# A change to a kernel

A Trainium2 kernel in raw Bass. Each change is traced through the code before it is run; then its result is given, and at the end why.

## The inputs

From the reference program:

~~~python
D_MODEL = 2048
BATCH = 1
SEQ = 256
DEPTH = 1
CHUNK = 64
EPS = 1e-6
GMLP_BLOCK = 128
GMLP_WIDTH = D_MODEL // 2
GMLP_GROUPS = 8
GMLP_GROUP_DIM = GMLP_WIDTH // GMLP_GROUPS
HEAD_DIM = 64
N_Q_HEADS = 16
N_KV_HEADS = 4
GQA_GROUP = N_Q_HEADS // N_KV_HEADS
WINDOW = 128
WINDOW_CHUNKS = WINDOW // CHUNK
Q_WIDTH = N_Q_HEADS * HEAD_DIM
KV_WIDTH = N_KV_HEADS * HEAD_DIM
N_BUCKETS = 32
MAX_DISTANCE = 128
D_FF = 4 * D_MODEL
CONV_WIDTH = 3
OFF_U = 0
OFF_V = OFF_U + GMLP_WIDTH
OFF_Q = OFF_V + GMLP_WIDTH
OFF_K = OFF_Q + Q_WIDTH
OFF_KV = OFF_K + KV_WIDTH
OFF_GA = OFF_KV + KV_WIDTH
OFF_GB = OFF_GA + D_MODEL
IN_COLS = OFF_GB + D_MODEL
kernel_name = "hybrid_gmlp_swa_sink_block"
_drawn_inputs = setup_inputs
def setup_inputs(seed: int = 0) -> dict:
    key = jax.random.key(seed)
    ks = jax.random.split(key, 20)
    f32 = jnp.float32
    nrm = lambda k, shp, sc: jax.random.normal(k, shp, f32) * sc
    return {
        "x": nrm(ks[0], (BATCH, SEQ, D_MODEL), 1.0),
        "ln_pre_mix": 1.0 + nrm(ks[1], (D_MODEL,), 0.05),
        "w_in": nrm(ks[2], (D_MODEL, IN_COLS), D_MODEL ** -0.5),
        "ln_v_g": 1.0 + nrm(ks[3], (GMLP_WIDTH,), 0.05),
        "ln_v_b": nrm(ks[4], (GMLP_WIDTH,), 0.02),
        "w_spatial": nrm(ks[5], (GMLP_GROUPS, GMLP_BLOCK, GMLP_BLOCK), GMLP_BLOCK ** -0.5),
        "b_spatial": 1.0 + nrm(ks[6], (GMLP_GROUPS, GMLP_BLOCK), 0.1),
        "rel_bias": nrm(ks[7], (N_BUCKETS, N_Q_HEADS), 0.2),
        "sinks": nrm(ks[8], (N_Q_HEADS,), 0.5),
        "w_a_out": nrm(ks[9], (GMLP_WIDTH, D_MODEL), GMLP_WIDTH ** -0.5),
        "w_b_out": nrm(ks[10], (Q_WIDTH, D_MODEL), Q_WIDTH ** -0.5),
        "w_o": nrm(ks[11], (D_MODEL, D_MODEL), D_MODEL ** -0.5),
        "ln_post_mix": 1.0 + nrm(ks[12], (D_MODEL,), 0.05),
        "ln_pre_ffn": 1.0 + nrm(ks[13], (D_MODEL,), 0.05),
        "w_up": nrm(ks[14], (D_MODEL, 2 * D_FF), D_MODEL ** -0.5),
        "conv_w": nrm(ks[15], (CONV_WIDTH, 2 * D_FF), CONV_WIDTH ** -0.5),
        "w_down": nrm(ks[16], (D_FF, D_MODEL), D_FF ** -0.5),
        "ln_post_ffn": 1.0 + nrm(ks[17], (D_MODEL,), 0.05),
    }
def setup_inputs(seed=0):
    import zlib
    import numpy as np
    out = dict(_drawn_inputs(seed))
    spreads = {}
    factors = {'ln_v_b': 5.617, 'sinks': 8.0}
    for name, (base, spread) in spreads.items():
        noise = np.random.default_rng([zlib.crc32(name.encode()), seed]).standard_normal(out[name].shape)
        drawn = base * np.exp(spread * noise) if base else spread * noise
        out[name] = __import__('jax').numpy.asarray(drawn.astype(out[name].dtype))
    for name, factor in factors.items():
        out[name] = (out[name] * factor).astype(out[name].dtype)
    return out
~~~

## The kernel

This version passes the check below. Parts that the changes do not touch are left out, as marked.

~~~python
import math
from contextlib import ExitStack
import concourse.bass as bass
from concourse import mybir
ALU = mybir.AluOpType
ACT = mybir.ActivationFunctionType
AX = mybir.AxisListType
F32 = mybir.dt.float32
F32R = mybir.dt.float32r
P = 128
S = 256
T = S // P
D = 2048
# ... lines 14 to 24 left out
FF = 4 * D
EPS = 1e-6
OFF_V = GW
OFF_Q = 2 * GW
OFF_GA = OFF_Q + QW + 2 * KVW
REL = 192
UNIT = 2048
HALF = UNIT // 2
RAW = 4
RING = 4
# ... lines 35 to 40 stand in the diff
N_GATE = N_U + 2 * 2 * GW // GC
N_Y = N_GATE + 2 * 2 * 2 * D // GC
N_WO = N_Y + 2 * 2 * D // GC
N_UP = N_WO + 2 * KD
N_DOWN = N_UP + 2 * 2 * 2 * FF // GC
N_END = N_DOWN + 2 * FF // P
G_QKV = 0
# ... lines 48 to 51 left out
G_END = G_UP + 2 * FF // GC
XPIECES = ((0, 1), (1, 2), (2, 3), (3, 4), (4, 8), (8, 16))
def block_program(nc, x, x_t, pre_gains, w_in, ln_v_g, ln_v_b, w_spatial, b_spatial, rel_bias, sinks, w_a_out, w_b_out,
                  w_o, ln_post_mix, w_up, conv_w, w_down, ln_post_ffn, bucket_onehot, out):
# ... lines 56 to 58 left out
    token_forms = nc.dram_tensor("token_forms", (STORED, P, 12 * P), F32, kind="Internal").ap()
# ... lines 60 to 62 left out
    with ExitStack() as ctx:
# ... lines 64 to 67 left out
        raw = sb("raw", [P, RAW, UNIT])
# ... lines 69 to 79 left out
        convw = sb("convw", [P, 3, 2 * FF // P])
# ... lines 81 to 87 left out
        arena = sb("arena", [P, 24640])
        def region(at, *shape):
            size = math.prod(shape)
            v = arena[:, at:at + size]
            names = "abc"[:len(shape)]
            if len(shape) > 1:
                v = v.rearrange(f"p ({' '.join(names)}) -> p {' '.join(names)}", **dict(zip(names, shape)))
            return v
# ... lines 96 to 122 left out
        junk_mix = region(13696, 2 * T, SW)
# ... lines 124 to 130 left out
        ffT = region(4096, FF // P, S)
# ... lines 132 to 136 left out
        yn = [region(20480, T, SW), region(4096, T, SW)]
        forms = actT[:].rearrange("p k a s -> p (k a s)")
        B1, B2, BT, BLK = 0, 512, 1536, 512
        b_hi, b_lo = forms[:, 0:7 * BLK], forms[:, 7 * BLK:14 * BLK]
        s_hi, s_lo = forms[:, 7168:7680], forms[:, 7680:8192]
        a_hi, a_lo = a_parts[:, 0, :], a_parts[:, 1, :]
        staged_forms = xs[:].rearrange("p r a s -> p (r a s)")
        st_x_hi, st_x_lo = (staged_forms[:, i * 512:(i + 1) * 512].rearrange("p (k s) -> p k s", k=2) for i in (0, 1))
# ... lines 145 to 150 stand in the diff
            return unit.sweep.src[:, unit.k:unit.k + 2, :].rearrange("p k s -> p (k s)")[:, P:4 * P]
        def part_of_actT(k):
            return actT[:, k:k + 2, :, :].rearrange("p k a s -> p (k a s)")
        EARLY = 2
        early_hi = [part_of_actT(8 + 4 * h) for h in range(EARLY)]
        early_lo = [part_of_actT(10 + 4 * h) for h in range(EARLY)]
        ps = ctx.enter_context(nc.psum_tensor("ps", [P, 8, 512], F32))
        raw_landed = [sem(f"raw_landed{i}") for i in range(RAW)]
# ... lines 159 to 165 left out
        small = {k: sem(f"{k}_landed") for k in ("relb", "onehot", "gains", "convw", "ws", "sink", "bsp",
                                                 "lnvg", "lnvb", "gain", "gain2")}
# ... lines 168 to 172 left out
        lo_ready = sem("lo_ready")
# ... lines 174 to 225 left out
        form_summed = sem("form_summed")
        form_hi = sem("form_hi")
# ... lines 228 to 245 left out
        WARM, WARM_OUT = 28, 29
        ROOT, RECIP = 32, 64
        MAX, TOP, SHIFT, SINKEXP, SUM, DEN, RDEN = range(7)
        ATT = (10, 9)
        SHIFTED = (6, 5)
        XC = 512
# ... lines 252 to 260 stand in the diff
                self.left = range(sevens[-1] + 1, units)
                self.done = (behind.done if behind else []) + [start + 2 * u + j + 1 for u in range(units)
# ... lines 263 to 272 stand in the diff
                self.sweep = sweep
                self.k = 2 * u
                self.before = sweep.start + 2 * u
                self.slot = u % RAW
                self.landed = 16 * (self.before // 2 // RAW + 1)
                sevens = [x for x in sweep.sevens if x < u]
                self.forms = FORMS[sweep.index] + len(sevens)
                self.place = sweep.place + 2 * (u - len(sevens))
                self.freed = sweep.start + 2 * (sevens[-1] + 1 if sevens else 0)
                self.seven = u in sweep.sevens
                self.first = u == sweep.sevens[0]
                self.last = u == sweep.sevens[-1]
                self.early_sums = self.first or self.seven and u - 2 not in sweep.sevens
            def free_at(self, j):
                place = self.place + j
                return self.sweep.done[place - RING] if place >= RING else self.sweep.ring_start + place - RING + 1
        WO_SUMS, WO_HALVES, DOWN_SUMS, DOWN_HI, DOWN_LO = SUMS * FORMS[1], HALVES_HI * FORMS[1], 3, 4, 3
# ... lines 290 to 303 stand in the diff
        YS = 3
        def head_at(i):
            return i // REP * REP + i % 2 * 2 + i % REP // 2
        def att_base(kv, n):
            return kv * sum(ATT) + n * ATT[0]
        block = ctx.enter_context(nc.Block())
        @block.sync
        def _(sp):
            def load(m, slot, src):
                if not (isinstance(m, int) and m == 0):
                    sp.wait_ge(lo_ready, 8 * m + (2 * slot - 6))
                dst = raw[:, slot, :].rearrange("p (k c) -> p k c", k=src.shape[1])
                sp.dma_start(dst, src).then_inc(raw_landed[slot], 16)
            def load_x(i):
                k0, k1 = XPIECES[i]
                sp.dma_start(xT[:, k0:k1, :], x_t[:, k0:k1, :]).then_inc(x_landed[i], 16)
            def units_a(m, w, c0, c1):
                for s in range(RAW):
                    load(m, s, w[:, s % 2 * 8:s % 2 * 8 + 8, bass.ds((c0, c1)[s // 2], GC)])
            def units_b(m, w, i, c0):
                for s in range(RAW):
                    load(m, s, w[:, bass.ds(8 * i + 2 * s, 2), c0:c0 + SW])
            load_x(0)
            for c in range(2):
                sp.dma_start(raw[:, 0, c * 512:(c + 1) * 512], w_in[:, 0, OFF_V + c * 512:OFF_V + (c + 1) * 512])\
                  .then_inc(first_half_landed[c], 16)
            load_x(1)
            for c, landed in enumerate((second_half_landed, raw_landed[0])):
                sp.dma_start(raw[:, 0, HALF + c * 512:HALF + (c + 1) * 512],
                             w_in[:, 1, OFF_V + c * 512:OFF_V + (c + 1) * 512]).then_inc(landed, 16)
            for k, landed in ((2, third_half_landed), (3, raw_landed[1])):
                load_x(k)
                sp.dma_start(raw[:, 1, k % 2 * HALF:(k % 2 + 1) * HALF], w_in[:, k, OFF_V:OFF_V + SW]).then_inc(landed, 16)
            load_x(4)
            for s in (2, 3):
                load(0, s, w_in[:, 2 * s:2 * s + 2, OFF_V:OFF_V + SW])
            load_x(5)
            for s in range(RAW):
                load(1, s, w_in[:, 8 + 2 * s:10 + 2 * s, OFF_V:OFF_V + SW])
                if s == 1:
                    sp.dma_start(xn, x.rearrange("(t p) d -> p t d", p=P)).then_inc(x_rows_landed, 16)
            sp.dma_start(relb[:], rel_bias).then_inc(small["relb"], 16)
            sp.dma_start(onehot[:], bucket_onehot).then_inc(small["onehot"], 16)
            sp.dma_start(sink_nat[:], sinks.partition_broadcast(P)).then_inc(small["sink"], 16)
            sp.dma_start(wsT, w_spatial).then_inc(small["ws"], 16)
            sp.dma_start(convw[:], conv_w).then_inc(small["convw"], 16)
            sp.dma_start(lnvg, ln_v_g.partition_broadcast(P)).then_inc(small["lnvg"], 16)
            sp.dma_start(lnvb, ln_v_b.partition_broadcast(P)).then_inc(small["lnvb"], 16)
            sp.dma_start(bsp, b_spatial.partition_broadcast(P)).then_inc(small["bsp"], 16)
            for base, turns, off in ((N_QKV // 8, (QW + 2 * KVW) // (2 * GC), OFF_Q),
                                     (N_U // 8, GW // (2 * GC), 0), (N_GATE // 8, 2 * D // (2 * GC), OFF_GA)):
                with sp.Fori(0, turns) as i:
                    units_a(i + base, w_in, i * (2 * GC) + off, i * (2 * GC) + (off + GC))
            with sp.Fori(0, D // (2 * GC)) as i:
                for s in range(RAW):
                    load(i + N_Y // 8, s, (w_a_out, w_b_out)[s % 2][:, :, bass.ds(i * (2 * GC) + s // 2 * GC, GC)])
            for sweep in range(2):
                for i in range(KD // 8):
                    units_b(N_WO // 8 + sweep * (KD // 8) + i, w_o, i, sweep * SW)
            for s in range(RAW):
                sp.wait_ge(lo_ready, N_UP + 2 * s - 6)
                both = w_up[:, 4 * s:4 * s + 4, :].rearrange("p k (g c) -> p g k c", g=2)[:, :, :, 0:GC]
                sp.dma_start(raw[:, s, :].rearrange("p (g k c) -> p g k c", g=2, k=4), both).then_inc(raw_landed[s], 16)
            def store_token_forms(u):
                sp.wait_ge(tokens_lo, u + 1)
                sp.dma_start(token_forms[bass.ds(u, 1), :, :].rearrange("o p c -> p (o c)"), staged_forms[:, 4 * P:16 * P].bitcast(F32))\
                  .then_inc(token_forms_stored, 16)
            for i in (1, 2):
                units_a(i + N_UP // 8, w_up, i * GC, i * GC + FF)
            with sp.Fori(3, FF // GC) as i:
                for s in range(RAW):
                    if s == 3:
                        store_token_forms(i - 3)
                    load(i + N_UP // 8, s, w_up[:, s % 2 * 8:s % 2 * 8 + 8, bass.ds(i * GC + s // 2 * FF, GC)])
            def load_token_forms(unit):
                parts = token_forms[unit.k // 2, :, :]
                if unit.seven:
                    if unit.part_landed > 16:
                        sp.wait_ge(half_used, unit.part_free)
                    sp.dma_start(s_parts[:, unit.part, :].bitcast(F32), parts[:, P:12 * P]).then_inc(s_parts_landed[unit.part], 16)
                else:
                    sp.wait_ge(half_used, unit.free_at(1))
                    sp.dma_start(xs[:, 2 * unit.pair:2 * unit.pair + 2, 1, :].bitcast(F32),
                                 parts[:, 0:4 * P].rearrange("p (k s) -> p k s", k=2)).then_inc(x_lo_landed[unit.pair], 16)
            for sweep in (down0, down1):
                for u in range(sweep.units):
                    unit = DownUnit(sweep, u)
                    sp.wait_ge(lo_ready, unit.before - 6)
                    sp.dma_start(raw[:, unit.slot, :].rearrange("p (k c) -> p k c", k=2),
                                 w_down[:, unit.k:unit.k + 2, (sweep.index - 1) * SW:sweep.index * SW])\
# ... lines 394 to 403 stand in the diff
                sp.dma_start(out[t * P:(t + 1) * P, c0:c1], x1[:, t, c0:c1]).then_inc(out_stored, 16)
            sp.wait_ge(out_stored, 16 * len(pieces))
        @block.gpsimd
        def _(pool):
            pool.memset(stat[:, WARM:WARM + 1], 1.0).then_inc(warm_set, 1)
            pool.memset(ident[:], 0.0).then_inc(pool_done, 1)
# ... lines 410 to 417 left out
            pool.wait_ge(small["ws"], 16)
            pool.memset(wsT[CHUNK:P, :, 0:CHUNK], 0.0).then_inc(pool_done, 1)
        @block.scalar
        def _(act):
            def split(m, h, fresh=False, free=None):
# ... lines 423 to 426 left out
                if not fresh:
                    act.wait_ge(half_used, 8 * m + (h - RING + 1 if free is None else free))
                act.activation(w_hi[:, h % RING, :], raw[:, h // 2, h % 2 * HALF:(h % 2 + 1) * HALF], ACT.Copy)\
                   .then_inc(hi_ready, 1)
            def split_xs(m, h, src, free=None):
                act.wait_ge(half_used, 8 * m + (h - RING + 1 if free is None else free))
                act.activation(xs[:, h % RING, 0, :], src, ACT.Copy)
# ... lines 434 to 444 left out
            def split_rows(which, before, quarter):
                for k in range(4 * quarter, 4 * quarter + 4):
                    act.wait_ge(tr_done, before + k + 1)
# ... lines 448 to 452 left out
            def split_first_rows(which, before, t):
                tokens = slice(t * P, (t + 1) * P)
                for k in range(4):
                    act.wait_ge(tr_done, before + 4 * t + k + 1)
                    act.activation(actT[:, k, 0, tokens], ps[:, 4 + k, tokens], ACT.Copy, scale=gvec[:, which, k:k + 1])\
                       .then_inc(hi_split, 1)
            def square(src, junk, col, done_sem=None):
                act.activation(junk, src, ACT.Square, accum_out=stat[:, col:col + 1]).then_inc(sq_done, 1)
            def root(col, t, before):
                act.wait_ge(ms_done, before + t + 1)
# ... lines 463 to 466 left out
            act.dma_start(gvec[:], pre_gains).then_inc(small["gains"], 16)
# ... lines 468 to 476 left out
            act.wait_ge(small["gains"], 16)
# ... lines 478 to 480 left out
            for h, k in ((4, 4), (5, None), (6, 6), (7, None)):
                if k is not None:
# ... lines 483 to 485 left out
            for h, k in ((0, 8), (1, 10), (2, 12), (3, 14), (4, None), (5, None), (6, None), (7, None)):
                if k is not None:
# ... lines 488 to 546 left out
            act.wait_ge(small["sink"], 16)
# ... lines 548 to 635 left out
            def round_sums(unit):
                n = SUMS * unit.forms
                sums = unit.sweep.sums
                act.wait_ge(form_summed, n + 2)
                act.activation(b_hi[:, BT:BT + 2 * BLK], sums[:, 0, :], ACT.Copy).then_inc(form_hi, 1)
                act.wait_ge(form_summed, n + 6)
                act.activation(s_hi[:, 0:3 * P], unit.sweep.s123, ACT.Copy)
                act.activation(s_hi[:, 3 * P:4 * P], unit.sweep.s4, ACT.Copy).then_inc(form_hi, 1)
                act.wait_ge(form_summed, n + 7)
                act.activation(b_hi[:, BT + 2 * BLK:BT + 4 * BLK], sums[:, 1, :], ACT.Copy).then_inc(hi_ready, 2)
            def b_half(unit, j):
                slot = (unit.place + j) % RING
                act.wait_ge(half_used, unit.free_at(j))
                act.activation(xs[:, slot, 0, :], unit.sweep.src[:, unit.k + j, :], ACT.Copy)
# ... lines 650 to 656 stand in the diff
                act.activation(b_hi[:, BT + 2 * BLK:BT + 4 * BLK], sums[:, 1, :], ACT.Copy).then_inc(hi_ready, 2)
            def middle(sweep):
                for u in sweep.middle:
                    unit = Unit(sweep, u)
                    if unit.seven:
                        round_given(unit)
                        if sweep is wo_sweep:
                            round_sums(unit)
                        else:
                            round_block_sums(DownUnit(sweep, u))
# ... lines 667 to 669 left out
            def copy_p1(sweep):
                act.wait_ge(half_used, sweep.sevens_done)
                act.activation(sweep.sums[:, 1, 0:BLK], ps[:, sweep.p_bank, :], ACT.Copy).then_inc(u_copied, 1)
# ... lines 673 to 675 left out
            act.dma_start(gain, ln_post_mix.partition_broadcast(P)).then_inc(small["gain"], 16)
            for h in range(2 * WO_SEVENS[0]):
                b_half(Unit(wo_sweep, h // 2), h % 2)
# ... lines 679 to 684 left out
            for h in range(wo_sweep.left[0] * 2, KD):
                if h == KD - 1:
                    copy_p1(wo_sweep)
                b_half(Unit(wo_sweep, h // 2), h % 2)
# ... lines 689 to 708 left out
            square(ps[:, 3, :], junk_mix[:, T + 1, 512:SW], LAST_SQ[0])
# ... lines 710 to 732 left out
            def round_tokens(it, first):
# ... lines 734 to 736 left out
                act.activation(st_x_hi, ffT[:, bass.ds(2 * it - 4, 2), :], ACT.Copy).then_inc(tokens_hi, 1)
# ... lines 738 to 752 left out
            with act.Fori(3, FF // GC) as it:
                up_turn(it)
            def round_u():
                act.activation(ident_r, ident[:], ACT.Copy)
                act.wait_ge(u_summed, 12)
                for t in range(T):
# ... lines 759 to 778 stand in the diff
                        act.wait_ge(c_summed, T + t + 1)
                        square(yn[0][:, t, :], actT[:, 2 * t:2 * t + 2, :, :], SWEEP_FFN + t)
            act.wait_ge(sq_done, 6 * T + 1)
            middle(down1)
            for h in range(down1.left[0] * 2, FF // P):
                if h == FF // P - 2:
                    copy_p1(down1)
                b_half(Unit(down1, h // 2), h % 2)
                if h == FF // P - 2:
# ... lines 788 to 797 left out
        def _(dve):
            def split(m, h, shifted=True):
                dve.wait_ge(hi_ready, 8 * m + (h + 1))
                lo = w_lo_shifted[h % RING] if shifted else w_lo[:, h % RING, :]
                dve.tensor_tensor(lo, raw[:, h // 2, h % 2 * HALF:(h % 2 + 1) * HALF],
                                  w_hi[:, h % RING, :].bitcast(F32), ALU.subtract).then_inc(lo_ready, 1)
            def split_xs(m, h, src):
                dve.wait_ge(hi_ready, 8 * m + (h + 1))
                dve.tensor_tensor(xs[:, h % RING, 1, :], src, xs[:, h % RING, 0, :].bitcast(F32), ALU.subtract)
# ... lines 807 to 818 left out
            def recip(col, t, before):
                dve.wait_ge(rt_done, before + t + 1)
                dve.reciprocal(stat[:, RECIP + col + t:RECIP + col + t + 1], stat[:, ROOT + col + t:ROOT + col + t + 1])\
                   .then_inc(rs_done, 1)
                dve.wait_ge(rs_done, before + t + 1)
# ... lines 824 to 831 left out
            def split_rows(which, before, quarter):
                for k in range(4 * quarter, 4 * quarter + 4):
                    dve.wait_ge(hi_split, before + k + 1)
# ... lines 835 to 837 left out
            def split_early(m, h):
                dve.wait_ge(hi_ready, 8 * m + (h + 1))
                dve.tensor_tensor(early_lo[h], raw[:, h // 2, h % 2 * HALF:(h % 2 + 1) * HALF],
                                  early_hi[h].bitcast(F32), ALU.subtract).then_inc(lo_ready, 1)
            def split_first_rows(which, before, t):
                tokens = slice(t * P, (t + 1) * P)
                for k in range(4):
                    dve.wait_ge(hi_split, before + 4 * t + k + 1)
# ... lines 846 to 853 left out
            dve.wait_ge(small["gains"], 16)
# ... lines 855 to 865 left out
            for h, k in ((4, 4), (5, None), (6, 6), (7, None)):
                if k is not None:
# ... lines 868 to 870 left out
            for h, k in ((0, 8), (1, 10), (2, 12), (3, 14), (4, None), (5, None), (6, None), (7, None)):
                if k is not None:
# ... lines 873 to 883 left out
                if h == 6:
                    dve.wait_ge(small["relb"], 16)
# ... lines 886 to 919 left out
            for h in range(8):
# ... lines 921 to 923 left out
                if h == 4:
                    dve.wait_ge(small["lnvg"], 16)
# ... lines 926 to 930 left out
            for h in range(8):
# ... lines 932 to 939 left out
                if h == 5:
                    dve.wait_ge(small["lnvb"], 16)
# ... lines 942 to 950 left out
            def gate_turn(kv, n, first=False):
# ... lines 952 to 998 left out
                if first:
                    dve.wait_ge(small["bsp"], 16)
# ... lines 1001 to 1026 left out
            def y_turn(i, first=False):
                m = i + N_Y // 8
                g = 4 * i + G_Y
                for h in range(8):
                    if first and h in (1, 3):
                        for q in (h - 1, h):
                            dve.wait_ge(br_hi, q + 1)
                            src = uT[:, 4 * q:4 * q + 4, :] if q < 2 else qT[:, 4 * q - G8:4 * q - G8 + 4, :]
                            dve.tensor_tensor(actT[:, 4 * q:4 * q + 4, 1, :], src,
# ... lines 1036 to 1064 left out
            def sum_forms(unit, done):
# ... lines 1066 to 1069 left out
                t13, t2, t4 = two(sweep.sums[:, 0, :]), sweep.sums[:, 1, 0:BLK], sweep.sums[:, 1, BLK:2 * BLK]
                b21, b22 = block[:, 2 * BLK:3 * BLK], block[:, 3 * BLK:4 * BLK]
                a11, a21 = sweep.src[:, unit.k, P:S], sweep.src[:, unit.k, 0:P]
                a12, a22 = sweep.src[:, unit.k + 1, P:S], sweep.src[:, unit.k + 1, 0:P]
                s1, s2, s3 = (sweep.s123[:, q * P:(q + 1) * P] for q in range(3))
                dve.wait_ge(lo_ready, done)
# ... lines 1076 to 1078 left out
                dve.wait_ge(form_summed, n + 1)
                dve.tensor_tensor(s2, s1, a11, ALU.subtract).then_inc(form_summed, 1)
                dve.tensor_tensor(s3, a11, a21, ALU.subtract).then_inc(form_summed, 1)
                dve.wait_ge(form_summed, n + 2)
                dve.tensor_tensor(t2, b22, sweep.sums[:, 0, 0:BLK], ALU.subtract).then_inc(form_summed, 1)
                dve.wait_ge(form_summed, n + 3)
                dve.tensor_tensor(sweep.s4, a12, s2, ALU.subtract).then_inc(form_summed, 1)
# ... lines 1086 to 1092 stand in the diff
                b21, b22 = block[:, 2 * BLK:3 * BLK], block[:, 3 * BLK:4 * BLK]
                dve.wait_ge(lo_ready, done)
                dve.wait_ge(raw_landed[unit.slot], unit.landed)
                dve.tensor_tensor(two(sums[:, 0, :]), quarters[:, :, 1, :], quarters[:, 0, :, :], ALU.subtract)\
                   .then_inc(form_summed, 1)
                dve.wait_ge(form_summed, unit.summed + 1)
                dve.tensor_tensor(t2, b22, sums[:, 0, 0:BLK], ALU.subtract).then_inc(form_summed, 1)
                dve.wait_ge(form_summed, unit.summed + 2)
                dve.tensor_tensor(t4, b21, t2, ALU.subtract).then_inc(form_summed, 1)
# ... lines 1102 to 1111 left out
            def rest_of_sums(unit):
# ... lines 1113 to 1115 left out
                rest(b_lo[:, BT:BT + 2 * BLK], sweep.sums[:, 0, :], b_hi[:, BT:BT + 2 * BLK]).then_inc(form_lo, 1)
                dve.wait_ge(form_hi, n + 5)
                rest(s_lo[:, 0:3 * P], sweep.s123, s_hi[:, 0:3 * P])
                rest(s_lo[:, 3 * P:4 * P], sweep.s4, s_hi[:, 3 * P:4 * P]).then_inc(form_lo, 1)
                dve.wait_ge(hi_ready, unit.before + 2)
                rest(b_lo[:, BT + 2 * BLK:BT + 4 * BLK], sweep.sums[:, 1, :], b_hi[:, BT + 2 * BLK:BT + 4 * BLK])\
                    .then_inc(lo_ready, 2)
            def rest_of_given_blocks(unit):
                dve.wait_ge(form_hi, unit.hi + 1)
                rest(b_lo[:, B2:BT], raw[:, unit.slot, 2 * BLK:4 * BLK], b_hi[:, B2:BT]).then_inc(form_lo, 1)
# ... lines 1126 to 1132 stand in the diff
                rest(b_lo[:, BT + 2 * BLK:BT + 4 * BLK], sums[:, 1, :], b_hi[:, BT + 2 * BLK:BT + 4 * BLK])\
                    .then_inc(lo_ready, 2)
            def stored_unit(unit):
                for j in range(2):
                    slot = (unit.place + j) % RING
                    dve.wait_ge(hi_ready, unit.before + j + 1)
                    rest(w_lo[:, slot, :], raw[:, unit.slot, j * HALF:(j + 1) * HALF], w_hi[:, slot, :]).then_inc(lo_ready, 1)
            def down_middle(sweep):
                for u in sweep.middle:
                    unit = DownUnit(sweep, u)
                    if not unit.seven:
                        stored_unit(unit)
                    else:
                        if not unit.first:
                            sum_blocks(unit, unit.before)
                        rest_of_given_blocks(unit)
                        rest_of_block_sums(unit)
            def b_half(unit, j):
                slot = (unit.place + j) % RING
                dve.wait_ge(hi_ready, unit.before + j + 1)
                rest(xs[:, slot, 1, :], unit.sweep.src[:, unit.k + j, :], xs[:, slot, 0, :])
                rest(w_lo[:, slot, :], raw[:, unit.slot, j * HALF:(j + 1) * HALF], w_hi[:, slot, :]).then_inc(lo_ready, 1)
            def middle(sweep):
                for u in sweep.middle:
                    unit, after = Unit(sweep, u), Unit(sweep, u + 1)
                    if unit.seven:
                        if not unit.early_sums:
                            sum_forms(unit, unit.before)
                        rest_of_given(unit)
                        rest_of_sums(unit)
                    else:
                        if after.early_sums:
                            sum_forms(after, unit.before)
                        b_half(unit, 0)
                        b_half(unit, 1)
            def sum_products(sweep):
                u, n = sweep.sums, 4 * sweep.index
                p5, p6, p7 = (ps[:, sweep.p_bank + q, :] for q in (1, 2, 3))
                dve.wait_ge(u_copied, sweep.index + 1)
                dve.tensor_tensor(u[:, 1, BLK:SW], p6, u[:, 1, 0:BLK], ALU.add).then_inc(u_summed, 1)
                dve.wait_ge(u_summed, n + 1)
                dve.tensor_tensor(u[:, 0, 0:BLK], p7, u[:, 1, BLK:SW], ALU.add).then_inc(u_summed, 1)
                dve.tensor_tensor(u[:, 1, BLK:SW], p5, u[:, 1, BLK:SW], ALU.add).then_inc(u_summed, 1)
                dve.wait_ge(u_summed, n + 2)
                dve.tensor_tensor(u[:, 0, BLK:SW], p5, u[:, 0, 0:BLK], ALU.add).then_inc(u_summed, 1)
            def add_sums(sweep, used):
                dve.wait_ge(half_used, used)
                dve.wait_ge(u_summed, 4 * sweep.index + 4)
                for t in range(T):
                    part = two(sweep.sums[:, t, :])
                    dve.tensor_tensor(part, ps[:, 4 + 2 * t:6 + 2 * t, :], part, ALU.add).then_inc(c_summed, 1)
            for h in range(2 * WO_SEVENS[0]):
                unit = Unit(wo_sweep, h // 2)
                if h == 2 * WO_SEVENS[0] - 1:
                    sum_forms(Unit(wo_sweep, WO_SEVENS[0]), unit.before + 1)
# ... lines 1188 to 1194 left out
            for h in range(wo_sweep.left[0] * 2, KD):
                if h == KD - 1:
                    sum_products(wo_sweep)
                b_half(Unit(wo_sweep, h // 2), h % 2)
            for i in range(2):
                m = N_WO // 8 + 2 + i
                for h in range(8):
# ... lines 1202 to 1204 left out
                    if i == 0 and h == 5:
                        dve.wait_ge(small["gain"], 16)
                        for t in range(T):
                            dve.wait_ge(sq_done, 2 * T + t + 1)
                            dve.tensor_tensor(x1[:, t, 0:SW], wo_sums[:, t, :], gain[:, 0:SW], ALU.mult).then_inc(sw_out, 1)
            m = N_UP // 8
            def residual(piece, t, parts=1):
# ... lines 1212 to 1214 left out
                if piece == 0 or piece * XC >= SW:
                    dve.wait_ge(sw_out, (T + 1 + (piece * XC - SW) // XC * t + t if piece else t + 1))
# ... lines 1217 to 1222 left out
            def last_out(c, dst, gains, ready, count):
                cols = slice(c * (SW // 2), (c + 1) * (SW // 2))
# ... lines 1225 to 1243 left out
            sweep_out(0, 0, x1[:, 0, SW:D], gain[:, SW:D], sq_done, 3 * T + 1)
            residual(0, 0)
            first_columns_mean(SWEEP_MIX, 0, 4 * T, 2)
            last_out(0, x1[:, 1, SW:D], gain[:, SW:D], sq_done, 4 * T)
# ... lines 1248 to 1253 left out
            last_out(1, x1[:, 1, SW:D], gain[:, SW:D], sq_done, 4 * T + 1)
# ... lines 1255 to 1277 left out
            def conv(g, local, it, src, dst, tile0):
                done = CONV * local
                dve.wait_ge(summed, g + 1)
                dve.tensor_tensor(src[:, :, 2:], src[:, :, 2:], rrow[:].unsqueeze(1).broadcast_to([P, 2, S]), ALU.mult)\
# ... lines 1282 to 1285 left out
                for a in range(2):
                    dve.tensor_scalar(dst[:, a, :], src[:, a, 2:2 + S], w(2, a), None, ALU.mult).then_inc(conv_step, 1)
                for i in (1, 0):
                    for a in range(2):
                        dve.wait_ge(conv_step, done + (2 * (1 - i) + a + 1))
                        dve.scalar_tensor_tensor(out=dst[:, a, :], in0=src[:, a, i:i + S], scalar=w(i, a),
# ... lines 1292 to 1300 left out
            def first_gate_conv():
                dve.wait_ge(small["convw"], 16)
# ... lines 1303 to 1306 left out
            def value_half(it, first=False):
# ... lines 1308 to 1312 left out
                conv(g, 2 * it + 1, it, vsum, cval, FF // P)
            def product(it):
                dve.wait_ge(gelu_done, it + 1)
                dve.wait_ge(conv_step, 2 * CONV * it + 2 * CONV)
                dve.tensor_tensor(ffT[:, bass.ds(2 * it, 2), :], gelu, cval, ALU.mult).then_inc(ff_done, 1)
            def sum_tokens(it):
                at = 2 * it - 4
                def tokens(k, t):
                    return ffT[:, bass.ds(at + k, 1), t * P:(t + 1) * P]
                s1, s2, s3, s4 = (token_sums[:, q:q + 1, :] for q in range(4))
# ... lines 1323 to 1329 left out
                dve.tensor_tensor(s4, a12, s2, ALU.subtract).then_inc(tokens_summed, 1)
            def rest_of_tokens(it):
                dve.wait_ge(tokens_hi, 2 * it - 2)
                dve.tensor_tensor(st_x_lo, ffT[:, bass.ds(2 * it - 4, 2), :], st_x_hi.bitcast(F32), ALU.subtract)
# ... lines 1334 to 1348 left out
                        product(it - 1)
            gate_half(0, first=True)
            up_turn(1, second=True)
            with dve.Fori(2, FF // GC) as it:
                up_turn(it)
            def rest_of_u():
                for t in range(T):
# ... lines 1356 to 1365 stand in the diff
                    product(FF // GC - 1)
            dve.wait_ge(ff_done, FF // GC)
            down_middle(down0)
            for h in range(down0.left[0] * 2, FF // P):
                if h == FF // P - 1:
                    sum_products(down0)
                if h // 2 >= STORED:
# ... lines 1373 to 1384 stand in the diff
                    sum_products(down1)
                if h // 2 >= STORED:
                    b_half(Unit(down1, h // 2), h % 2)
                elif h % 2:
                    stored_unit(DownUnit(down1, h // 2))
                if h == FF // P - 2:
                    rest_of_u()
            dve.wait_ge(small["gain2"], 16)
            for t in range(T):
                dve.wait_ge(sq_done, 5 * T + t + 2)
                dve.tensor_tensor(yn[0][:, t, :], yn[0][:, t, :], gain2[:, 0:SW], ALU.mult).then_inc(sw_out, 1)
            def result(t, sweep, outs, c0=0, c1=SW):
                dve.wait_ge(sw_out, outs)
                part = x1[:, t, sweep * SW + c0:sweep * SW + c1]
                dve.scalar_tensor_tensor(out=part, in0=yn[sweep][:, t, c0:c1],
# ... lines 1400 to 1403 left out
            sweep_out(0, 0, yn[1][:, 0, :], gain2[:, SW:D], sq_done, 6 * T + 2)
# ... lines 1405 to 1408 left out
            last_out(0, yn[1][:, 1, :], gain2[:, SW:D], sq_done, 7 * T + 1)
            last_mean(FFN_OUT, 1, 7 * T + 2, 6)
            last_out(1, yn[1][:, 1, :], gain2[:, SW:D], sq_done, 7 * T + 2)
            recip(FFN_OUT, 1, 4 * T)
            result(1, 0, 2 * T + 3, 0, SW // 2)
            result(1, 0, 2 * T + 3, SW // 2, SW)
            result(1, 1, 4 * T + 1, 0, SW // 2)
            result(1, 1, 4 * T + 2, SW // 2, SW)
        @block.tensor
        def _(pe):
# ... lines 1419 to 1424 left out
            def half_a(m, h, k0, bank, rows_before):
# ... lines 1426 to 1433 left out
                pe.wait_ge(lo_ready, 8 * m + (h + 1))
# ... lines 1435 to 1452 left out
            def narrow_early(m, h, columns, bank):
                pe.wait_ge(lo_ready, 8 * m + (h + 1))
# ... lines 1455 to 1459 left out
            def pair_a(m, h0, k0, k_first, k_last, bank, lo_first=False, branch_lo=False, wide_next=False):
# ... lines 1461 to 1472 left out
                def run_lo(signal):
                    for h in (h0, h0 + 1):
                        pe.wait_ge(lo_ready, 8 * m + (h + 1))
# ... lines 1476 to 1492 left out
            def half_b(ready, slot, bank, first, last):
                x_hi, x_lo = xs[:, slot, 0, :], xs[:, slot, 1, :]
                pe.wait_ge(lo_ready, ready)
                for t in range(T):
                    tokens = slice(t * P, (t + 1) * P)
                    for xpart, wpart in ((x_hi, w_hi), (x_hi, w_lo), (x_lo, w_hi)):
                        for c in range(2):
                            ins = pe.matmul(ps[:, bank + 2 * t + c, :], xpart[:, tokens],
                                            wpart[:, slot, c * 512:(c + 1) * 512],
                                            start=(first and xpart is x_hi and wpart is w_hi),
                                            stop=(last and xpart is x_lo))
                ins.then_inc(half_used, 1)
            def last_halves(m, between=None, products=None):
# ... lines 1506 to 1513 left out
                for h in range(4, 8):
                    if products and h == 7:
                        products()
                    pe.wait_ge(lo_ready, 8 * m + (h + 1))
# ... lines 1518 to 1526 left out
            def half_v(k):
# ... lines 1528 to 1535 left out
                for xpart, wpart in ((x_hi, w_hi), (x_lo, w_hi), (x_hi, w_lo)):
                    if wpart is w_lo:
                        pe.wait_ge(lo_ready, k + 1)
                    elif k < 2 and xpart is x_lo:
                        pe.wait_ge(lo_split, k + 1)
                    for c in range(2):
                        if k < 2 and c == 1 and xpart is x_hi and wpart is w_hi:
                            pe.wait_ge(hi_ready, k + 1)
                        for t in range(T):
                            ins = pe.matmul(ps[:, 4 + 2 * t + c, :], xpart[:, t * P:(t + 1) * P],
                                            wpart[:, slot, c * 512:(c + 1) * 512],
                                            start=(k == 0 and xpart is x_hi and wpart is w_hi),
                                            stop=(k == KD - 1 and wpart is w_lo))
# ... lines 1549 to 1573 left out
            def bias_table():
                pe.wait_ge(z_gelu, T)
                pe.wait_ge(rb_perm, 1)
                pe.wait_ge(small["onehot"], 16)
# ... lines 1578 to 1645 left out
            def seven_products(unit):
                p_bank, c_bank = unit.sweep.p_bank, 4 - unit.sweep.p_bank
                down = unit.sweep is not wo_sweep
# ... lines 1649 to 1665 left out
                p1 = (a_given(0), b(B1), p_bank, True)
# ... lines 1667 to 1669 left out
                p5 = (a_sum(0), b(BT), p_bank + 1, True)
                p6 = (a_sum(1), b(BT + 2 * BLK), p_bank + 2, True)
                p7 = (a_sum(2), b(BT + BLK), p_bank + 3, True)
# ... lines 1673 to 1679 left out
                pe.wait_ge(lo_ready, unit.before + 2)
                together((p4, p6)).then_inc(half_used, 2)
            def ordinary(unit, j, first=False, last=False):
                if unit.sweep is not wo_sweep and unit.stored and j == 0:
                    pe.wait_ge(x_lo_landed[unit.pair], unit.x_lo_at)
                half_b(unit.before + j + 1, (unit.place + j) % RING, 4 - unit.sweep.p_bank, first, last)
            def middle(sweep):
                for u in sweep.middle:
                    unit = Unit(sweep, u) if sweep is wo_sweep else DownUnit(sweep, u)
# ... lines 1689 to 1693 left out
            for h in range(2 * WO_SEVENS[0]):
                ordinary(Unit(wo_sweep, h // 2), h % 2, first=h == 0)
            pe.wait_ge(summed, G_UP)
            middle(wo_sweep)
            for h in range(wo_sweep.left[0] * 2, KD):
                ordinary(Unit(wo_sweep, h // 2), h % 2, last=h == KD - 1)
# ... lines 1700 to 1731 left out
                    turn_rows(place // 2 + 1)
            spread_rrow(4, 2)
            with pe.Fori(1, FF // GC) as it:
                group_turn(it + N_UP // 8, 2 * it + G_UP)
            def add_products():
                pe.wait_ge(u_rest, T)
# ... lines 1738 to 1751 stand in the diff
            for h in range(down1.left[0] * 2, FF // P - 4):
                ordinary(DownUnit(down1, h // 2), h % 2)
            last_halves(N_END // 8 - 1, products=add_products)
_INS = ["x", "x_t", "pre_gains", "w_in", "ln_v_g", "ln_v_b", "w_spatial", "b_spatial", "rel_bias", "sinks", "w_a_out",
        "w_b_out", "w_o", "ln_post_mix", "w_up", "conv_w", "w_down", "ln_post_ffn"]
_OUTS = [((1, S, D), "float32")]
# ... lines 1758 to 1766 left out
def kernel(**inputs):
# ... lines 1768 to 1775 left out
    laid["conv_w"] = inputs["conv_w"].reshape(3, 2 * FF // P, P).transpose(2, 0, 1)
# ... lines 1777 to 1787 left out
    got = tuple(r.results[0][f"out_{i}_dram"] for i in range(len(_OUTS)))
    return got[0]
~~~

## The check

Each version is built for the chip and then run in the instruction-level simulator with its race detector on. The run must end, and the outputs must be finite and agree with the reference within bounds. A version can fail by a data race, a semaphore race, a deadlock, NaN or inf, wrong values, a read of memory that it has not written, or a refusal by the build. The simulator fills memory that was never written with NaN and refuses most reads of bytes that still belong to an earlier tile.

## Change 1, to the kernel above

~~~diff
--- before.py
+++ after.py
@@ -35,6 +35,7 @@
 GC = 256
 SW = 1024
 STORED = FF // GC - 2
+FIRST = 3
 N_VSG = 0
 N_QKV = N_VSG + KD
 N_U = N_QKV + 2 * 2 * (QW + 2 * KVW) // GC
@@ -145,6 +146,7 @@
         st_s_hi, st_s_lo = (staged_forms[:, i * 512:(i + 1) * 512].rearrange("p (q s) -> p q s", q=4) for i in (2, 3))
         u_hi, u_lo, ident_r = forms[:, 0:2048], forms[:, 2048:4096], forms[:, 4096:4096 + P]
         gain2 = region(22528, D)
+        sums1 = region(22528, T, SW)
         wo_sums = region(19840, T, SW)
         wo_s123, wo_s4 = region(23168, 3 * P), region(23552, P)
         def given(unit):
@@ -252,9 +254,10 @@
         WARM_PASSES = 9
         SUMS, HALVES_HI = 7, 5
         class Sweep:
-            def __init__(self, index, start, units, sevens, src, sums, s123, s4, p_bank, behind=None):
+            def __init__(self, index, start, units, sevens, src, sums, s123, s4, p_bank, behind=None, block_sums=None):
                 self.index, self.start, self.units, self.sevens = index, start, units, sevens
                 self.src, self.sums, self.s123, self.s4, self.p_bank = src, sums, s123, s4, p_bank
+                self.block_sums = sums if block_sums is None else block_sums
                 self.place = behind.place + 2 * (behind.units - len(behind.sevens)) if behind else 0
                 self.ring_start = behind.ring_start if behind else start
                 self.middle = range(sevens[0], sevens[-1] + 1)
@@ -263,10 +266,10 @@
                                                                if u not in sevens for j in range(2)]
                 self.sevens_done = start + 2 * sevens[-1] + 2
         WO_SEVENS = (3, 5)
-        DOWN_SEVENS = [tuple(range(4, 30, 2))] * 2
+        DOWN_SEVENS = [tuple(range(FIRST, STORED, 2))] * 2
         wo_sweep = Sweep(0, N_WO, KD // 2, WO_SEVENS, gates, wo_sums, wo_s123, wo_s4, 0)
         down0 = Sweep(1, N_DOWN, FF // P // 2, DOWN_SEVENS[0], ffT, yn[0], None, None, 0)
-        down1 = Sweep(2, N_DOWN + FF // P, FF // P // 2, DOWN_SEVENS[1], ffT, yn[1], None, None, 4, behind=down0)
+        down1 = Sweep(2, N_DOWN + FF // P, FF // P // 2, DOWN_SEVENS[1], ffT, yn[1], None, None, 4, behind=down0, block_sums=sums1)
         FORMS = (0, len(WO_SEVENS), len(WO_SEVENS) + len(DOWN_SEVENS[0]))
         class Unit:
             def __init__(self, sweep, u):
@@ -290,14 +293,14 @@
         class DownUnit(Unit):
             def __init__(self, sweep, u):
                 super().__init__(sweep, u)
-                self.stored = RAW <= u < STORED
+                self.stored = FIRST <= u < STORED
                 n = self.forms - FORMS[1]
                 self.summed, self.hi, self.lo = WO_SUMS + DOWN_SUMS * n, WO_HALVES + DOWN_HI * n, WO_HALVES + DOWN_LO * n
                 self.part, self.part_landed = n % 2, 16 * (n // 2 + 1)
                 used = [w.start + 2 * v + 2 for w in (down0, down1) for v in w.sevens]
                 self.part_free = used[n - 2]
                 self.pair = self.place % RING // 2
-                before = [Unit(w, v) for w in (down0, down1)[:sweep.index] for v in range(RAW, STORED)
+                before = [Unit(w, v) for w in (down0, down1)[:sweep.index] for v in range(FIRST, STORED)
                           if v not in w.sevens and (w is not sweep or v < u)]
                 self.x_lo_at = 16 * (1 + sum(v.place % RING // 2 == self.pair for v in before))
         CONV = 6
@@ -394,10 +397,12 @@
                       .then_inc(raw_landed[unit.slot], 16)
                     if sweep is down0 and u == 2:
                         store_token_forms(STORED - 1)
-                    if sweep is down0 and u == RAW:
+                    if sweep is down0 and u == FIRST:
                         sp.wait_ge(token_forms_stored, 16 * STORED)
-                    if RAW <= u - 1 < STORED:
+                    if FIRST <= u - 1 < STORED:
                         load_token_forms(DownUnit(sweep, u - 1))
+            sp.wait_ge(lo_ready, down1.sevens_done)
+            sp.dma_start(gain2, ln_post_ffn.partition_broadcast(P)).then_inc(small["gain2"], 16)
             pieces = [(0, 0, SW), (0, SW, D)] + [(1, c, c + SW // 2) for c in range(0, D, SW // 2)]
             for i, (t, c0, c1) in enumerate(pieces):
                 sp.wait_ge(fin, i + 1)
@@ -650,7 +655,7 @@
                 act.wait_ge(raw_landed[unit.slot], unit.landed)
                 act.activation(w_hi[:, slot, :], raw[:, unit.slot, j * HALF:(j + 1) * HALF], ACT.Copy).then_inc(hi_ready, 1)
             def round_block_sums(unit):
-                sums = unit.sweep.sums
+                sums = unit.sweep.block_sums
                 act.wait_ge(form_summed, unit.summed + 1)
                 act.activation(b_hi[:, BT:BT + 2 * BLK], sums[:, 0, :], ACT.Copy).then_inc(form_hi, 1)
                 act.wait_ge(form_summed, unit.summed + 3)
@@ -759,20 +764,19 @@
                     act.activation(u_hi[:, t * SW:(t + 1) * SW], yn[1][:, t, :], ACT.Copy).then_inc(u_rounded, 1)
             act.wait_ge(ff_done, 4)
             act.wait_ge(token_forms_stored, 16 * STORED)
-            for h in range(8):
+            for h in range(2 * FIRST):
                 b_half(Unit(down0, h // 2), h % 2)
                 if h == 3:
                     copy_out(G_END - 1, 2, N_DOWN)
                     gelu_of(FF // GC - 1)
             act.wait_ge(ff_done, FF // GC)
-            act.dma_start(gain2, ln_post_ffn.partition_broadcast(P)).then_inc(small["gain2"], 16)
             middle(down0)
             for h in range(down0.left[0] * 2, FF // P):
                 if h == FF // P - 1:
                     copy_p1(down0)
                 b_half(Unit(down0, h // 2), h % 2)
             load_root_table(2)
-            for h in range(8):
+            for h in range(2 * FIRST):
                 b_half(Unit(down1, h // 2), h % 2)
                 if h == 3:
                     for t in range(T):
@@ -1086,7 +1090,7 @@
                 dve.wait_ge(form_summed, n + 5)
                 dve.tensor_tensor(t4, b21, t2, ALU.subtract).then_inc(form_summed, 1)
             def sum_blocks(unit, done):
-                sums = unit.sweep.sums
+                sums = unit.sweep.block_sums
                 block = raw[:, unit.slot, :]
                 quarters = block.rearrange("p (a b c) -> p a b c", a=2, b=2)
                 t2, t4 = sums[:, 1, 0:BLK], sums[:, 1, BLK:2 * BLK]
@@ -1126,7 +1130,7 @@
                 dve.wait_ge(form_hi, unit.hi + 2)
                 rest(b_lo[:, B1:B2], raw[:, unit.slot, 0:BLK], b_hi[:, B1:B2]).then_inc(form_lo, 1)
             def rest_of_block_sums(unit):
-                sums = unit.sweep.sums
+                sums = unit.sweep.block_sums
                 dve.wait_ge(form_hi, unit.hi + 4)
                 rest(b_lo[:, BT:BT + 2 * BLK], sums[:, 0, :], b_hi[:, BT:BT + 2 * BLK]).then_inc(form_lo, 1)
                 dve.wait_ge(hi_ready, unit.before + 2)
@@ -1356,10 +1360,10 @@
                     dve.wait_ge(u_rounded, t + 1)
                     dve.tensor_tensor(u_lo[:, t * SW:(t + 1) * SW], yn[1][:, t, :],
                                       u_hi[:, t * SW:(t + 1) * SW].bitcast(F32), ALU.subtract).then_inc(u_rest, 1)
-            for h in range(8):
+            for h in range(2 * FIRST):
                 unit = Unit(down0, h // 2)
-                if h == 7:
-                    sum_blocks(DownUnit(down0, RAW), unit.before + 1)
+                if h == 2 * FIRST - 1:
+                    sum_blocks(DownUnit(down0, FIRST), unit.before + 1)
                 b_half(unit, h % 2)
                 if h == 3:
                     value_half(FF // GC - 1)
@@ -1373,12 +1377,12 @@
                     b_half(Unit(down0, h // 2), h % 2)
                 elif h % 2:
                     stored_unit(DownUnit(down0, h // 2))
-            for h in range(8):
+            for h in range(2 * FIRST):
                 unit = Unit(down1, h // 2)
                 b_half(unit, h % 2)
                 if h == 3:
                     add_sums(down0, N_DOWN + FF // P)
-            sum_blocks(DownUnit(down1, RAW), unit.before + 2)
+            sum_blocks(DownUnit(down1, FIRST), unit.before + 2)
             down_middle(down1)
             for h in range(down1.left[0] * 2, FF // P):
                 if h == FF // P - 2:
@@ -1738,14 +1742,14 @@
                 for part in (u_hi, u_lo):
                     for bank in range(4):
                         pe.matmul(ps[:, bank, :], ident_r, part[:, bank * BLK:(bank + 1) * BLK], start=False, stop=False)
-            for h in range(8):
+            for h in range(2 * FIRST):
                 ordinary(DownUnit(down0, h // 2), h % 2, first=h == 0)
             pe.wait_ge(summed, G_END)
             middle(down0)
             for h in range(down0.left[0] * 2, FF // P):
                 ordinary(DownUnit(down0, h // 2), h % 2, last=h == FF // P - 1)
             pe.wait_ge(u_summed, 8)
-            for h in range(8):
+            for h in range(2 * FIRST):
                 ordinary(DownUnit(down1, h // 2), h % 2, first=h == 0)
             pe.wait_ge(c_summed, 2 * T)
             middle(down1)
~~~

### Trace

1. The hunks, in order.
 - `FIRST = 3`: the first seven-product unit of a down sweep.
 - `sums1 = region(22528, T, SW)`: arena floats 22528..24576, the same bytes as `gain2`.
 - `Sweep` gains `block_sums`; it defaults to `sums`, and `down1` takes `sums1`.
 - `DOWN_SEVENS`: range(4,30,2), 13 units, becomes range(3,30,2), 14 units.
 - `DownUnit.stored` and `x_lo_at`: the lower bound moves from RAW to FIRST.
 - sync: the `token_forms_stored` wait moves to u == 3, loads start at unit 3, and `gain2` is loaded after the loop behind `lo_ready`.
 - scalar: `block_sums` in the rounding, 6 leading halves instead of 8, and the old `gain2` DMA removed.
 - vector: `block_sums` in two helpers, 6 leading halves, earlier first `sum_blocks`.
 - tensor: 6 leading halves in both sweeps.

2. Schedule by hand. There are 32 units. `middle` is 3..29, `left` is 30, 31, and `STORED` is 30. The scalar, vector and tensor engines run halves 0..5, units 3..29, then halves 60..63. In down1 the tensor loop `range(60, 60)` is empty and `last_halves` runs h = 4..7, which are halves 60..63. No half is skipped or doubled.

3. Are the ring slots of `last_halves` still right? `down1.place` = 2*(32-14) = 36, and unit 30 of down1 has place 36+2*(30-14) = 68, slot 0. Before the change it was 38+2*17 = 72, also slot 0. The slot expression in `last_halves` is left out, but every slot it could name is the same as before.

4. Ring reuse. Unit 4 has place 6, pair 1. `free_at(1)` reads `done[3]` = start+4, the second half of unit 1, which held places 2 and 3. The sync load of `xs` pair 1 waits for that. For down1 half 0, place 36 gives `done[32]` = start0+61, unit 30's first half, slot 0. Half 3 gives `done[35]` = start0+64. These agree.

5. `x_lo_landed` counts. Loads go to units 4, 6, ..., 28 of each sweep. `before` counts `range(FIRST, STORED)` without sevens, the same set. Unit 4 expects 16 on pair 1; unit 6 has place 8, pair 0, and expects 16; unit 8 has pair 1 and expects 32. In the tensor engine `stored` is true for exactly these ordinary units, and the vector `down_middle` takes `stored_unit` for the same ones. Units 30 and 31 take `b_half` on the vector engine because `h // 2 >= STORED`.

6. `s_parts` counts. n runs 0..13 in down0 and 14..27 in down1, so parity continues: down1 unit 3 is n = 14, part 0, expecting 128, the eighth load. Its `part_free` is `used[12]`, down0 unit 27. Down0 unit 7, n = 2, waits `half_used` for unit 3's end, start+8. The sync queue reaches this at u = 8, with the raw load for unit 8 already issued and unit 4's `x_lo` already loaded at u = 5. The tensor engine can finish unit 3, so there is no cycle.

7. Are the token forms there for units 3 and 29? The loop stores 0..28 and the u == 2 turn stores 29. At u == 3 sync waits 16*30, and unit 3's load comes at u = 4. That wait needs only the u == 2 store and earlier ones, so it does not block itself.

8. The unguarded first `s_parts` load moves earlier. At u = 4 it follows `lo_ready` >= N_DOWN+2; formerly u = 5 gave N_DOWN+4. Through the scalar `b_half` waits this proves `half_used` >= N_DOWN-2 rather than N_DOWN, so the last two up-projection halves may still be read by the tensor engine. If `s_parts` shared bytes with their operands, this would be a race. The definition of `s_parts` is left out; no printed line shows such an overlap, so this remains an open risk.

9. First `sum_blocks` in down0. At h == 5 it waits `lo_ready` N_DOWN+5, posted by the vector `b_half` of half 4. That follows `value_half` and `product` at h == 3 on the same engine, so the gate buffers under `yn[0]` have had their last vector reads. The scalar gelu is ordered by `gelu_done` inside `product`. Raw slot 3 is covered by `raw_landed[3] >= unit.landed`. `form_summed` advances three per seven from WO_SUMS, matching `summed`.

10. Forms in `actT`. `act.wait_ge(ff_done, FF // GC)` still precedes `middle(down0)`; it requires the last value product and therefore the last up-projection sums. `pe.wait_ge(summed, G_END)` still precedes the seven products, of which p1, p5, p6 and p7 go to banks 0..3, so the earlier start does not catch undrained PSUM. The act `copy_out` at h == 3 falls within the 6 halves.

11. Why do the down1 sums move? `yn[1]` is 4096..6144, which is `ffT` k = 0..7, and unit 3 reads k = 6, 7. Writing block sums there would destroy unit 3's source. All three users, `sum_blocks`, `round_block_sums` and `rest_of_block_sums`, now name `block_sums`. `copy_p1(down1)` still writes `yn[1]`, but after `half_used` >= start1+60, when unit 3 is long finished.

12. Does `sums1` meet `gain2`? The new DMA waits `lo_ready` >= `down1.sevens_done` = start1+58+2. Unit 29 posts exactly that with `.then_inc(lo_ready, 2)` on its last read of `sums[:, 1, :]`. The scalar reads precede it through `form_hi` and `hi_ready`. The Trainium skill says an engine-attached increment fires on completion, so the overwrite is ordered. The vector engine waits `small["gain2"]` before its first use, and sync needs no later vector work before issuing, so no deadlock arises. The region ends at 24576 of 24640.

13. End of down0. `copy_p1(down0)` waits start0+60, the end of unit 29, before overwriting `yn[0]`; `sum_products` follows through `u_copied`. The down1 squares use `actT` as junk after `free_at` has proved `half_used` start0+64. `round_u` follows down1's `copy_p1`, so its `forms` writes fall after the last seven.

14. Weighing. Counts, slots, the moved sums and the moved gain all agree. The riskiest visible new access is the `gain2` overwrite of `sums1`, closed by `sp.wait_ge(lo_ready, down1.sevens_done)`. The remaining doubt is a data race on the earlier `s_parts` load, whose memory is not printed. The forecast is a pass.

Verdict before the run: it passes the check (chance of passing: 66 in 100).

### Result

The version passed the check. It also gave the right result on a Trainium2 chip.

## Why change 1 passed

A near version failed with a data race:

~~~text
RaceCondition: Single-core race (core 0)
READ(arena) without proper synchronization with prior op WRITE(arena) which is DVE instruction #1745, but this READ is only synchronized with DVE instructions through #1742.
Prior Instruction I-4250 : DVE TensorTensor wait:S[raw_landed3]>=1088 out=[dt.float32@arena_set+13696:[[24640, 128], [1, 1024]]] in=[dt.float32@raw_set+6656:[[8192, 128], [1024, 2], [1, 512]], dt.float32@raw_set+6144:[[8192, 128], [1, 1024]]] op=AluOpType.subtract  update:S[form_summed]++1
[cut]
~~~

From that version to this one (the hunks that bear on the fault; 3 others are left out):

~~~diff
--- before.py
+++ after.py
@@ -147,5 +147,5 @@
         u_hi, u_lo, ident_r = forms[:, 0:2048], forms[:, 2048:4096], forms[:, 4096:4096 + P]
         gain2 = region(22528, D)
-        sums1 = region(13696, T, SW)
+        sums1 = region(22528, T, SW)
         wo_sums = region(19840, T, SW)
         wo_s123, wo_s4 = region(23168, 3 * P), region(23552, P)
@@ -269,5 +270,5 @@
         wo_sweep = Sweep(0, N_WO, KD // 2, WO_SEVENS, gates, wo_sums, wo_s123, wo_s4, 0)
         down0 = Sweep(1, N_DOWN, FF // P // 2, DOWN_SEVENS[0], ffT, yn[0], None, None, 0)
-        down1 = Sweep(2, N_DOWN + FF // P, FF // P // 2, DOWN_SEVENS[1], ffT, sums1, None, None, 4, behind=down0)
+        down1 = Sweep(2, N_DOWN + FF // P, FF // P // 2, DOWN_SEVENS[1], ffT, yn[1], None, None, 4, behind=down0, block_sums=sums1)
         FORMS = (0, len(WO_SEVENS), len(WO_SEVENS) + len(DOWN_SEVENS[0]))
         class Unit:
@@ -401,4 +402,6 @@
                     if FIRST <= u - 1 < STORED:
                         load_token_forms(DownUnit(sweep, u - 1))
+            sp.wait_ge(lo_ready, down1.sevens_done)
+            sp.dma_start(gain2, ln_post_ffn.partition_broadcast(P)).then_inc(small["gain2"], 16)
             pieces = [(0, 0, SW), (0, SW, D)] + [(1, c, c + SW // 2) for c in range(0, D, SW // 2)]
             for i, (t, c0, c1) in enumerate(pieces):
@@ -768,5 +771,4 @@
                     gelu_of(FF // GC - 1)
             act.wait_ge(ff_done, FF // GC)
-            act.dma_start(gain2, ln_post_ffn.partition_broadcast(P)).then_inc(small["gain2"], 16)
             middle(down0)
             for h in range(down0.left[0] * 2, FF // P):
@@ -1089,5 +1091,5 @@
                 dve.tensor_tensor(t4, b21, t2, ALU.subtract).then_inc(form_summed, 1)
             def sum_blocks(unit, done):
-                sums = unit.sweep.sums
+                sums = unit.sweep.block_sums
                 block = raw[:, unit.slot, :]
                 quarters = block.rearrange("p (a b c) -> p a b c", a=2, b=2)
~~~

Starting the sevens at unit 3 makes the old place for `down1`'s block sums unusable. `yn[1]` is arena floats 4096 to 6144, `ffT` k 0 to 7, and unit 3 reads k 6 and 7. The passing kernel began at unit 4, k 8, after the eight leading halves had used those rows.

The new place holds by address. `ffT = region(4096, FF // P, S)` ends at 4096 + 64*256 = 20480, `yn[0]` ends at 22528, and `sums1 = region(22528, T, SW)` starts there. Its bytes are also `gain2`'s, so the early load from the scalar queue is gone and sync loads it behind `sp.wait_ge(lo_ready, down1.sevens_done)`, 504 + 60 = 564, which unit 29's last remainder posts.

The near version had `sums1` at 13696, inside `ffT` from the middle of k 37. The message's write, 1024 floats at 13696 after `raw_landed3` >= 1088, is `sum_blocks` for `down1` unit 19 (before 542, 16*68). It covers k 37.5 to 41.5, so it hits rows of units 18 to 20. The reader is cut: likely a read of `ffT` for one of them, synchronized only through DVE #1742 against write #1745. The rule is from the code and the message: two compute instructions that use the same arena bytes, at least one of them writing, need an ordering wait between them, or on one engine an explicit drain. That the near version's values would also be wrong is not run.

The trace in hindsight. The forecast was right. Steps 11 and 12 decided it: unit 3's source lies under `yn[1]`, and the later `gain2` load is held by 564 on `lo_ready`. Step 11 is incomplete: it did not compare `sums1` with the end of `ffT`, 20480 against 22528, the comparison the near version's 13696 fails. The result settles step 8's open doubt for the simulated run: the earlier `s_parts` load, behind N_DOWN+2 = 442 instead of 444, raised no race. The `s_parts` definition stays left out. Step 3's `last_halves` slot, step 9's gate buffers and gelu order, and step 13's place of `round_u` rested on left-out lines; the pass raised no fault there.

To carry over. When a change starts a unit earlier and moves its scratch within a shared arena, compute the scratch's range against every tensor still being read, here all of `ffT`, and check that the next owner of those bytes waits for the scratch's last read.
